# A change to a kernel

A Trainium2 kernel in Tile. Each change is traced through the code before it is run; then its result is given, and at the end why.

## The inputs

From the reference program:

~~~python
D_MODEL = 1024
BATCH = 1
SEQ = 512
DEPTH = 1
HEAD_DIM = 64
N_FOX_HEADS = 8
N_DIL_HEADS = 8
FOX_WIDTH = N_FOX_HEADS * HEAD_DIM
DIL_WIDTH = N_DIL_HEADS * HEAD_DIM
MIX_WIDTH = FOX_WIDTH + DIL_WIDTH
IN_WIDTH = 3 * FOX_WIDTH + N_FOX_HEADS + 3 * DIL_WIDTH
DILATION_PATTERNS = ((128, 1), (512, 4), (2048, 16))
Q_BLOCK = 128
RMS_EPS = 1e-6
NEG_INF = -1e30
PEER_HEADS = 8
PEER_NKEYS = 128
PEER_EXPERTS = PEER_NKEYS * PEER_NKEYS
PEER_TOPK = 16
PEER_QDIM = 256
PEER_HALF = PEER_QDIM // 2
PEER_CHUNK = 128
kernel_name = "hybrid_fox_dilated_peer_block"
_drawn_inputs = setup_inputs
def setup_inputs(seed: int = 0) -> dict:
    key = jax.random.key(seed)
    ks = jax.random.split(key, 14)
    f32 = jnp.float32
    sd = D_MODEL ** -0.5
    x = jax.random.normal(ks[0], (BATCH, SEQ, D_MODEL), f32)
    norm1_g = 1.0 + 0.05 * jax.random.normal(ks[1], (DEPTH, D_MODEL), f32)
    w_in = jnp.concatenate([
        sd * jax.random.normal(ks[2], (DEPTH, D_MODEL, 3 * FOX_WIDTH), f32),
        0.1 * sd * jax.random.normal(ks[3], (DEPTH, D_MODEL, N_FOX_HEADS), f32),
        sd * jax.random.normal(ks[4], (DEPTH, D_MODEL, 3 * DIL_WIDTH), f32),
    ], axis=-1)
    b_forget = 3.0 + 0.1 * jax.random.normal(ks[5], (DEPTH, N_FOX_HEADS), f32)
    w_out = MIX_WIDTH ** -0.5 * jax.random.normal(ks[6], (DEPTH, MIX_WIDTH, D_MODEL), f32)
    norm2_g = 1.0 + 0.05 * jax.random.normal(ks[7], (DEPTH, D_MODEL), f32)
    peer_wq = sd * jax.random.normal(ks[8], (DEPTH, D_MODEL, PEER_HEADS * PEER_QDIM), f32)
    peer_subkeys = PEER_HALF ** -0.5 * jax.random.normal(ks[9], (DEPTH, PEER_HEADS, 2, PEER_NKEYS, PEER_HALF), f32)
    peer_u = sd * jax.random.normal(ks[10], (DEPTH, PEER_EXPERTS, D_MODEL), f32)
    peer_v = (PEER_HEADS ** -0.5) * jax.random.normal(ks[11], (DEPTH, PEER_EXPERTS, D_MODEL), f32)
    normf_g = 1.0 + 0.05 * jax.random.normal(ks[12], (D_MODEL,), f32)
    return {"x": x, "norm1_g": norm1_g, "w_in": w_in, "b_forget": b_forget, "w_out": w_out,
            "norm2_g": norm2_g, "peer_wq": peer_wq, "peer_subkeys": peer_subkeys,
            "peer_u": peer_u, "peer_v": peer_v, "normf_g": normf_g}
def setup_inputs(seed=0):
    import zlib
    import numpy as np
    out = dict(_drawn_inputs(seed))
    spreads = {}
    factors = {'b_forget': 23.76}
    for name, (base, spread) in spreads.items():
        noise = np.random.default_rng([zlib.crc32(name.encode()), seed]).standard_normal(out[name].shape)
        drawn = base * np.exp(spread * noise) if base else spread * noise
        out[name] = __import__('jax').numpy.asarray(drawn.astype(out[name].dtype))
    for name, factor in factors.items():
        out[name] = (out[name] * factor).astype(out[name].dtype)
    return out
~~~

## The kernel

This version passes the check below. Parts that the changes do not touch are left out, as marked.

~~~python
import math
from contextlib import ExitStack, contextmanager
import numpy as np
import concourse.bass as bass
import concourse.tile as tile
from concourse import mybir
from concourse._compat import with_exitstack
F32 = mybir.dt.float32
F32R = mybir.dt.float32r
BF16 = mybir.dt.bfloat16
F16 = mybir.dt.float16
I32 = mybir.dt.int32
U32 = mybir.dt.uint32
AF = mybir.ActivationFunctionType
ALU = mybir.AluOpType
AX = mybir.AxisListType
PSUM = bass.MemoryType.PSUM
P = 128
T = 512
D = 1024
KC = D // P
TB = T // P
HD = 64
NH = 8
NHEAD = 8
TOPK = 16
HK = NHEAD * TOPK
NKEY = 128
DT = T - P
EPS = 1e-6
NEG = -1e30
SENT = -3.0e38
WC = 256
INV_SQRT2 = 1.0 / math.sqrt(2.0)
NB = 8
GT = 32
NG = DT // GT
GS = 2.0 ** 15
NPAIR = NKEY // 2
ET = mybir.EngineType
HP = 100
GF = 1.01
SPILL = 28
D0_SPILL = 4
RF = 1.04
RAWB = 2
HB = 4
SLOPES = [2.0 ** (-8.0 * (h + 1) / NH) for h in range(NH)]
D_GATHER = 2
CA, CB = 4, 12
NCAND = CA * TOPK + CB * 4
def merge(*streams):
    live = [[0.0, total, gen] for gen, total in streams]
    while live:
        s = min(live, key=lambda e: e[0] / e[1])
        try:
            s[0] += next(s[2])
        except StopIteration:
            live.remove(s)
@with_exitstack
def tile_kernel(ctx: ExitStack, tc: tile.TileContext, x, w_in, w_f, b_f, w_out, wq, skT, u, v, uT, g1, g2, g2r, gfr,
                cident, ciota, ciota16, cmask, cdist, cmult, csel, out):
    nc = tc.nc
    def pool(name, bufs=1, space=None, stack=ctx):
        kw = {"space": space} if space is not None else {}
        return stack.enter_context(tc.tile_pool(name=name, bufs=bufs, reuse_waits="tile", **kw))
    gdram = pool("gdram", space=bass.MemoryType.DRAM)
    Gd = gdram.tile([NG, P, NKEY * GT], F32, name="Gd")
    hres = gdram.tile([T, D], F32, name="hres")
    Hd = [gdram.tile([P, 2, DT], F32, name=f"Hd{n}") for n in range(SPILL)]
    cpool = pool("cpool")
    small = pool("small", bufs=2)
    keep = pool("keep")
    xh = keep.tile([P, KC, T], F32R, name="xh")
    xl = keep.tile([P, KC, T], F32R, name="xl")
    xn0 = keep.tile([P, D], F32, name="xn0")
    eidx = keep.tile([P, HK], I32, name="eidx")
    g0 = keep.tile([P, HK], F32, name="g0")
    wst = pool("wst", bufs=2)
    pj = pool("pj", bufs=2, space=PSUM)
    ident = cpool.tile([P, P], F32, name="ident")
    one = cpool.tile([P, 1], F32, name="one")
    identb = cpool.tile([P, P], BF16, name="identb")
    bft = cpool.tile([P, 1], F32, name="bft")
    iota = cpool.tile([P, NKEY], F16, name="iota")
    iota16 = cpool.tile([P, TOPK], BF16, name="iota16")
    def rstd_of(ss, n, name):
        var = small.tile([P, n], F32, name=name + "v")
        nc.vector.tensor_scalar(var, ss, 1.0 / D, EPS, op0=ALU.mult, op1=ALU.add)
        sq = small.tile([P, n], F32, name=name + "s")
        nc.scalar.activation(sq, var, AF.Sqrt)
        r = small.tile([P, n], F32, name=name + "r")
        nc.vector.reciprocal(r, sq)
        t = small.tile([P, n], F32, name=name + "t")
        nc.vector.scalar_tensor_tensor(t, r, -0.5, r, op0=ALU.mult, op1=ALU.mult)
        nc.vector.tensor_mul(t, t, var)
        r2 = small.tile([P, n], F32, name=name + "q")
        nc.vector.scalar_tensor_tensor(r2, t, 1.5, r, op0=ALU.add, op1=ALU.mult)
        return r2
    def warm(func, src):
        t = small.tile([P, 1], F32, name="warm")
        nc.scalar.activation(t, src, func)
    def split(hi, lo, src):
        nc.scalar.activation(hi, src, AF.Copy)
        nc.vector.tensor_sub(lo, src, hi.bitcast(F32))
    def normed(pp, sp, src, b0, ss, g, name, then=None):
        diag = sp.tile([P, 2, P], F32, name="diag", bufs=2)
        with tc.high_priority(offset=HP):
            r = rstd_of(ss, 2, name)
            at = nc.vector.tensor_tensor(diag, ident[:, None, :].to_broadcast([P, 2, P]), r[:, :, None].to_broadcast([P, 2, P]), ALU.mult)
        if then is not None:
            with behind(at):
                then()
        sl = slice(b0 * P, (b0 + 2) * P)
        for kc in range(KC):
            if kc % 2 == 0:
                pt = pp.tile([P, 2, 2, P], F32, name="xt")
            for e in range(2):
                nc.tensor.matmul(pt[:, kc % 2, e, :], src[:, e, kc * P:(kc + 1) * P], diag[:, e, :], start=True, stop=True)
            pf = pt[:, kc % 2].rearrange("p b t -> p (b t)")
            hi = nc.scalar.activation(xh[:, kc, sl], pf, AF.Copy, scale=g[:, kc:kc + 1])
            lo = nc.vector.scalar_tensor_tensor(xl[:, kc, sl], pf, g[:, kc:kc + 1], xh[:, kc, sl].bitcast(F32), op0=ALU.mult,
                                                op1=ALU.subtract)
        return r, at, (hi, lo)
    def mm3(ps, lhs, rhs):
        n = len(lhs)
        i = 0
        for (lh, ll), (rh, rl) in zip(lhs, rhs):
            for a, c in ((lh, rh), (lh, rl), (ll, rh)):
                nc.tensor.matmul(ps, a, c, start=(i == 0), stop=(i == 3 * n - 1))
                i += 1
    XT = [(xh[:, k, :], xl[:, k, :]) for k in range(KC)]
    XD = [(xh[:, k, P:], xl[:, k, P:]) for k in range(KC)]
    @contextmanager
    def behind(*insts):
        with ExitStack() as stack:
            for i in insts:
                stack.enter_context(tc.issue_after(getattr(i, "ins", i)))
            yield
    class Feed:
        def __init__(self, pl, items):
            self.pl, self.items, self.raw, self.parts, self.at = pl, items, {}, {}, 0
            for i in range(RAWB):
                self.load(i)
        def start(self):
            self.split(0)
            self.load(RAWB)
        def load(self, i):
            if i < len(self.items):
                src, blocks = self.items[i]
                self.raw[i] = raw = self.pl.tile([P, KC, WC], F32, name="wraw", bufs=RAWB)
                flat = raw.rearrange("p k n -> p (k n)")
                if not blocks and src.shape[-1] < KC * WC:
                    nc.sync.dma_start(flat[:, :src.shape[-1]], src)
                elif blocks:
                    nc.sync.dma_start(flat.rearrange("p (c f) -> p c f", c=2), src.rearrange("c p f -> p c f"))
                else:
                    nc.sync.dma_start(flat, src)
        def split(self, i):
            if i < len(self.items):
                hi = self.pl.tile([P, KC, WC], F32R, name="whi")
                lo = self.pl.tile([P, KC, WC], F32R, name="wlo")
                raw = self.raw.pop(i)
                src, blocks = self.items[i]
                if not blocks and src.shape[-1] < KC * WC:
                    hi, lo, raw = [t.rearrange("p k n -> p (k n)")[:, :KC * P].rearrange("p (k n) -> p k n", k=KC) for t in (hi, lo, raw)]
                with tc.high_priority(offset=HP) if HP and i > 1 else ExitStack():
                    split(hi, lo, raw)
                if blocks:
                    hi, lo = [t.rearrange("p k n -> p (k n)").rearrange("p (c k e) -> p c k e", c=2, k=KC) for t in (hi, lo)]
                self.parts[i] = hi, lo
        def get(self):
            i = self.at
            self.at += 1
            self.split(i + 1)
            self.load(i + 1 + RAWB)
            return self.parts.pop(i)
    def u_item(n):
        return uT[2 * n:2 * n + 2], True
    def cols(w, n):
        return [(w[0][:, k, n * P:(n + 1) * P], w[1][:, k, n * P:(n + 1) * P]) for k in range(KC)]
    def full(w):
        return [(w[0][:, k, :], w[1][:, k, :]) for k in range(KC)]
    def toks(m, b):
        return [(h[:, b * P:(b + 1) * P], l[:, b * P:(b + 1) * P]) for h, l in m]
# ... lines 186 to 191 left out
    with ExitStack() as st:
        hx = pool("hx", stack=st)
        h2 = [hx.tile([P, 2, D], F32, name="h2a")]
        abf = pool("abf", stack=st)
        maskb = abf.tile([P, P], BF16, name="maskb")
        ndist = abf.tile([P, TB, P], F32, name="ndist")
        sel = abf.tile([P, NH, P], BF16, name="sel")
        mult = abf.tile([P, TB, P], BF16, name="mult")
        cpart = abf.tile([P, T], BF16, name="cpart")
        qkv = pool("qkv", stack=st)
        qss = [qkv.tile([P, 2, 4, T], F32R, name=f"qs{i}") for i in range(2)]
        kTs = [qkv.tile([P, 4, T], F32R, name=f"kT{i}") for i in range(2)]
        vss = [qkv.tile([P, TB, WC], F32, name=f"vs{i}") for i in range(2)]
        with ExitStack() as s1:
            xp = pool("xsp", stack=s1)
            xs = [h2[0], xp.tile([P, 2, D], F32, name="xs")]
            fp = pool("fgp", stack=s1)
            xt = pool("xtp", bufs=6, space=PSUM, stack=s1)
            junk = [xp.tile([P, D], BF16, name=f"junk{e}") for e in range(2)]
            g1c = xp.tile([P, KC], F32, name="g1c")
# ... lines 212 to 223 left out
            ss = small.tile([P, TB], F32, name="n1ss")
# ... lines 225 to 229 left out
            with tc.manual_schedule(engines={ET.Pool}):
                first = nc.gpsimd.memset(cpart, 0.0)
                tc.add_manual_dep(first.ins, sums.ins.name, mybir.DependencyInfo(mybir.DependencyClass.Sync, mybir.DependencyReason.DATA),
# ... lines 233 to 239 left out
            pf = pj.tile([P, T], F32, name="pj")
# ... lines 241 to 244 left out
            dd, ln = [fp.tile([P, T], F32, name=n) for n in ("dd", "ln")]
# ... lines 246 to 250 left out
            def gates():
                nc.vector.tensor_scalar(dd, dd, -1.0, None, op0=ALU.add)
                is0 = fp.tile([P, T], F32, name="is0")
# ... lines 254 to 267 left out
                p1 = fp.tile([P, T], BF16, name="p1")
                nc.vector.tensor_scalar(p1, cum, -1.0, None, op0=ALU.mult)
                nc.vector.scalar_tensor_tensor(cum, cum, -1.0, p1, op0=ALU.mult, op1=ALU.subtract)
                p2 = fp.tile([P, T], BF16, name="p2")
# ... lines 272 to 277 left out
            def project(g):
                qs, kT, vs = qss[g % 2], kTs[g % 2], vss[g % 2]
                for kind in range(3):
                    w = feed.get()
                    for n in range(2):
                        ps = pj.tile([P, T], F32, name="pj")
# ... lines 284 to 305 left out
        mixh = mixp.tile([P, KC, T], F32R, name="mixh")
        mixl = mixp.tile([P, KC, T], F32R, name="mixl")
# ... lines 308 to 312 left out
        def scores(g, i, pr):
            qs, kT = qss[g % 2], kTs[g % 2]
            n = (i + 1) * P
            z = wk.tile([P, 2], F32, name="zs")
            rz = wk.tile([P, 2], F32, name="rz")
            res = []
            for e in range(2):
                h = 2 * pr + e
                s = pS.tile([P, T], F32, name="s")
                for part in range(2):
                    nc.tensor.matmul(s[:, :n], qs[:, part, h, i * P:n], kT[:, h, :n], start=(part == 0), stop=(part == 1 and g >= 2))
                m = wk.tile([P, 1], F32, name="m")
                p = wk.tile([P, T], F32, name="p", bufs=4)
# ... lines 326 to 343 left out
        def trans(i, p):
            n = (i + 1) * P
            t = pT.tile([P, T], F32, name="t")
            for j in range(i + 1):
                nc.tensor.transpose(t[:, j * P:(j + 1) * P], p[:, j * P:(j + 1) * P], ident)
            pt = wk.tile([P, T], F32, name="pt", bufs=4)
            nc.scalar.activation(pt[:, :n], t[:, :n], AF.Copy)
            return pt
        def attend(g):
# ... lines 353 to 356 left out
            for step in range(len(units) + 2):
# ... lines 358 to 361 left out
                if 0 <= step - 2 < len(units):
                    i, pr = units[step - 2]
                    pts = s2_.pop(step - 2)
                    if pr == 0:
                        o = pO.tile([P, 2, P], F32, name="o")
# ... lines 367 to 376 left out
        for g in range(4):
            if g < 3:
                merge((project(g + 1), 6.0), (attend(g), 10.0))
            else:
                merge((attend(g), 10.0))
        s3.close()
        hp = pool("hp", stack=st)
        h2.append(hp.tile([P, 2, D], F32, name="h2b"))
        for e in range(2):
            nc.sync.dma_start(h2[1][:, e, :], x[(2 + e) * P:(3 + e) * P, :])
        xt = pool("xtp2", bufs=6, space=PSUM, stack=st)
        g2b = hp.tile([P, D], F32, name="g2b")
        g2t = hp.tile([P, KC], F32, name="g2t")
        junk = [hp.tile([P, WC], F32, name=f"junk{e}") for e in range(2)]
        nc.scalar.dma_start(g2b, g2r)
        nc.scalar.dma_start(g2t, g2)
        MX = [(mixh[:, k, :], mixl[:, k, :]) for k in range(KC)]
        sq = small.tile([P, TB, D // WC], F32, name="sq")
        for c in range(D // WC):
            w = feed.get()
            sl = slice(c * WC, (c + 1) * WC)
            if c == D // WC - 1:
                warm(AF.Sqrt, sq[:, 0, c - 1:c])
            for b in range(0, TB, 2):
                ps = pj.tile([P, T], F32, name="pj").rearrange("p (b c) -> p b c", b=2)
                for e in range(2):
                    mm3(ps[:, e, :], toks(MX, b + e), full(w))
                hb = h2[b // 2]
                nc.vector.tensor_add(hb[:, :, sl], hb[:, :, sl], ps)
                nc.scalar.activation(junk[0], hb[:, 0, sl], AF.Square, accum_out=sq[:, b, c:c + 1])
                hs = hb[:, 1, sl]
                nc.vector.tensor_tensor_reduce(out=junk[1], in0=hs, in1=hs, scale=1.0, scalar=0.0, op0=ALU.mult, op1=ALU.add,
                                               accum_out=sq[:, b + 1, c:c + 1])
                if c == D // WC - 1:
                    ss = small.tile([P, 2], F32, name="n2ss")
                    nc.vector.tensor_reduce(ss, sq[:, b:b + 2, :], axis=AX.X, op=ALU.add)
                    rs, norm2, _ = normed(xt, hp, hb, b, ss, g2t, "n2")
                    if b == 0:
                        nc.vector.scalar_tensor_tensor(xn0, hb[:, 0, :], rs[:, 0:1], g2b, op0=ALU.mult, op1=ALU.mult)
        for b in range(2):
            nc.sync.dma_start(hres[2 * b * P:2 * (b + 1) * P, :].rearrange("(b p) d -> p b d", p=P), h2[b])
    rowp = pool("rowp", bufs=4)
    accp = pool("accp")
    acc = accp.tile([P, D], F32, name="acc")
    hid0 = accp.tile([P, HK], F32, name="hid0")
    a0 = accp.tile([P, HK], F32, name="a0")
    nc.gpsimd.memset(acc, 0.0)
    def gathers():
        rows = {}
        slots = [(u, k) for k in range(HK)] + [(v, k) for k in range(HK)]
        def issue(n):
            if n < len(slots):
                tab, k = slots[n]
                rows[n] = rowp.tile([P, D], F32, name="row")
                nc.gpsimd.indirect_dma_start(out=rows[n], out_offset=None, in_=tab,
                                             in_offset=bass.IndirectOffsetOnAxis(ap=eidx[:, k:k + 1], axis=0))
        for n in range(3):
            issue(n)
        for n, (tab, k) in enumerate(slots):
            issue(n + 3)
            t = rows.pop(n)
            if tab is u:
                nc.vector.tensor_tensor_reduce(out=t, in0=t, in1=xn0, scale=1.0, scalar=0.0, op0=ALU.mult,
                                               op1=ALU.add, accum_out=hid0[:, k:k + 1])
                if k % TOPK == TOPK - 1:
                    sl = slice(k - TOPK + 1, k + 1)
                    nc.scalar.activation(a0[:, sl], hid0[:, sl], AF.Gelu)
                    nc.vector.tensor_mul(a0[:, sl], a0[:, sl], g0[:, sl])
            else:
                nc.vector.scalar_tensor_tensor(acc, t, a0[:, k:k + 1], acc, op0=ALU.mult, op1=ALU.add)
            yield 1.0
    def take(gen, n):
        for _ in range(n):
            try:
                yield next(gen)
            except StopIteration:
                return
    def hidden(uu, c, out_):
        ps = pj.tile([P, T], F32, name="pj")
        mm3(ps[:, :DT], [(uu[0][:, c, k, :], uu[1][:, c, k, :]) for k in range(KC)], XD)
        nc.scalar.activation(out_, ps[:, :DT], AF.Gelu)
    with ExitStack() as st:
        hsp = pool("hsp", bufs=HB, stack=st)
        rq = pool("rq", stack=st)
        vv = [rq.tile([P, 2 * NHEAD, TOPK], F32, name=f"vv{b}") for b in range(TB)]
        ii = [rq.tile([P, 2 * NHEAD, TOPK], U32, name=f"ii{b}") for b in range(TB)]
        rp = pool("rp", bufs=2, stack=st)
        def spill(fd, n0, n1):
            for n in range(n0, n1):
                uu = fd.get()
                hs = hsp.tile([P, 2, DT], F32, name="hs")
                for c in range(2):
                    hidden(uu, c, hs[:, c, :])
                    yield 1.0
                nc.scalar.dma_start(Hd[n], hs)
        def top16(vals, idx, src, width, name):
            w = rp.tile([P, width], F32, name=name + "w")
            nc.vector.max(vals[:, 0:8], src)
            nc.vector.max_index(idx[:, 0:8], vals[:, 0:8], src)
            nc.vector.match_replace(w, vals[:, 0:8], src, SENT)
            nc.vector.max(vals[:, 8:16], w)
            nc.vector.max_index(idx[:, 8:16], vals[:, 8:16], w)
        with ExitStack() as s2:
            qp = pool("qp", bufs=2, stack=s2)
            skt = qp.tile([P, 2 * NHEAD, NKEY], F32, name="skt", bufs=1)
            nc.scalar.dma_start(skt, skT)
            pc = pool("pc", bufs=6, space=PSUM, stack=s2)
            def queries():
                pend = None
                for h in range(NHEAD + 1):
                    cur = None
                    if h < NHEAD:
                        with behind(*([norm2] if h == 0 else ())):
                            w = feed.get()
                        qT = qp.tile([P, 2, T], F32, name="qT")
                        pss = [pj.tile([P, T], F32, name="pj") for n in range(2)] if h == 0 else None
                        if h == 0:
                            for e in range(2):
                                sl = slice(e * T // 2, (e + 1) * T // 2)
                                for n in range(2):
                                    mm3(pss[n][:, sl], cols(w, n), [(hi[:, sl], lo[:, sl]) for hi, lo in XT])
                        for n in range(2):
                            ps = pss[n] if h == 0 else pj.tile([P, T], F32, name="pj")
                            if h > 0:
                                mm3(ps, cols(w, n), XT)
                            nc.scalar.activation(qT[:, n, :], ps, AF.Copy)
                            yield 1.0
                        cur = (h, qT)
                    if pend is not None:
                        ph_, qT_ = pend
                        for n in range(2):
                            hp_ = 2 * ph_ + n
                            ps = pc.tile([P, TB, NKEY], F32, name="psc")
# ... lines 510 to 517 left out
        with ExitStack() as s2:
# ... lines 519 to 523 left out
            def pairs(b):
                v4 = vv[b].rearrange("p (h two) k -> p h two k", two=2)
                cand = lp.tile([P, NHEAD, NCAND], F32, name="cand")
# ... lines 527 to 532 left out
                cs = lp.tile([P, NHEAD, TOPK], F32, name="cs")
                ci = lp.tile([P, NHEAD, TOPK], U32, name="ci")
# ... lines 535 to 537 left out
                gg = (g0 if b == 0 else lp.tile([P, HK], F32, name="gg")).rearrange("p (h k) -> p h k", k=TOPK)
                ex = lp.tile([P, NHEAD, TOPK], F32, name="ex")
                nc.vector.tensor_tensor(ex, cs, cs[:, :, 0:1].to_broadcast([P, NHEAD, TOPK]), ALU.subtract)
                cif = ci.rearrange("p h k -> p (h k)")
                di = lp.tile([P, 5, HK], U32, name="di")
# ... lines 543 to 547 left out
                df = lp.tile([P, 5, HK], F32, name="df")
                nc.vector.tensor_copy(df, di)
                iib = lp.tile([P, 2 * NHEAD, TOPK], BF16, name="iib")
                nc.vector.tensor_copy(iib, ii[b])
                yield 3.0
                nc.scalar.activation(ex, ex, AF.Exp)
                nc.vector.scalar_tensor_tensor(df[:, 2, :], df[:, 2, :], float(-3 * CA), df[:, 0, :], op0=ALU.add, op1=ALU.subtract)
                nc.vector.tensor_sub(df[:, 3, :], df[:, 3, :], df[:, 1, :])
                ms = df[:, 4, None, :].to_broadcast([P, 2, HK])
                nc.vector.tensor_tensor(df[:, 2:4, :], df[:, 2:4, :], ms, ALU.mult)
                ab = lp.tile([P, 2, HK, 2], BF16, name="ab")
                twice = [P, 2, HK, 2]
                nc.vector.tensor_tensor(ab, df[:, 0:2, :, None].to_broadcast(twice), df[:, 2:4, :, None].to_broadcast(twice), ALU.add)
                i4 = iib.rearrange("p (h two) k -> p h two k", two=2)
                res = lp.tile([P, 2, HK], F32, name="sel2")
                yield 1.5
                sm = lp.tile([P, NHEAD, 1], F32, name="sm")
                nc.vector.tensor_reduce(sm, ex, axis=AX.X, op=ALU.add)
                nc.vector.reciprocal(sm, sm)
                nc.vector.tensor_tensor(gg, ex, sm.to_broadcast([P, NHEAD, TOPK]), ALU.mult)
                yield 1.0
                eq = lp.tile([P, 2 * HK, TOPK], BF16, name="eq")
                pair = [P, 2 * HK, TOPK // 2, 2]
                nc.vector.tensor_tensor(eq.rearrange("p n (a two) -> p n a two", two=2),
                                        ab.rearrange("p s n two -> p (s n) two")[:, :, None, :].to_broadcast(pair),
                                        iota16.rearrange("p (a two) -> p a two", two=2)[:, None].to_broadcast(pair), ALU.is_equal)
                yield 2.4
                for two in range(2):
                    e4 = eq[:, two * HK:(two + 1) * HK, :].rearrange("p (h k) a -> p h k a", k=TOPK)
                    nc.vector.tensor_tensor(e4, e4, i4[:, :, two, None, :].to_broadcast([P, NHEAD, TOPK, TOPK]), ALU.mult)
                yield 2.4
                for half in (8, 4, 2):
                    nc.vector.tensor_add(eq[:, :, 0:half], eq[:, :, 0:half], eq[:, :, half:2 * half])
                nc.vector.tensor_add(res.rearrange("p s n -> p (s n)"), eq[:, :, 0], eq[:, :, 1])
                yield 2.6
                if b == 0:
                    nc.vector.scalar_tensor_tensor(eidx, res[:, 0, :], float(NKEY), res[:, 1, :], op0=ALU.mult, op1=ALU.add)
                    return
                pt = ptr.tile([P, 3, P], F32, name="ptr")
                for n, src in enumerate((res[:, 0, :], res[:, 1, :], gg.rearrange("p h k -> p (h k)"))):
                    nc.tensor.transpose(pt[:, n, :], src, ident)
                tri = lp.tile([P, 2, P, 2], F16, name="tri")
                trg = lp.tile([P, P], F32, name="trg")
                tg2 = lp.tile([P, 2, P, 2], F16, name="tg2")
                nc.scalar.activation(tri, pt[:, 0:2, :, None].to_broadcast([P, 2, P, 2]), AF.Copy)
                nc.scalar.activation(trg, pt[:, 2, :], AF.Copy, scale=GS)
                nc.scalar.activation(tg2[:, 0], trg[:, :, None].to_broadcast([P, P, 2]), AF.Copy)
                nc.vector.tensor_tensor(tg2[:, 1], trg[:, :, None].to_broadcast([P, P, 2]), tg2[:, 0], ALU.subtract)
                yield 2.0
                for t0 in range(0, P, NB):
                    yield from table(b, t0, tri, tg2)
            tab, work = {}, []
            def table(b, t0, tri, tg2):
                ts_ = slice(t0, t0 + NB)
                pair = [P, NB, NKEY // 2, 2]
                def pairs_of(t):
                    return t.rearrange("p t (i two) -> p t i two", two=2)
                ib = iota.rearrange("p (i two) -> p i two", two=2)[:, None].to_broadcast(pair)
                o2 = ohp.tile([P, NB, NKEY], F16, name="o2")
                nc.vector.tensor_tensor(pairs_of(o2), ib, tri[:, 1, ts_, None, :].to_broadcast(pair), ALU.is_equal)
                o1 = ohp.tile([P, NB, NKEY], F16, name="o1")
                nc.vector.tensor_tensor(pairs_of(o1), ib, tri[:, 0, ts_, None, :].to_broadcast(pair), ALU.is_equal)
                og = ohp.tile([P, 2, NB, NKEY], F16, name="og")
                for n in range(2):
                    nc.vector.tensor_tensor(pairs_of(og[:, n]), pairs_of(o1), tg2[:, n, ts_, None, :].to_broadcast(pair), ALU.mult)
                work.append([b, t0, o2, og, None])
                yield from advance()
            def advance():
                if len(work) > 2 or (work and work[0][4]):
                    b, t0, _, _, pgs = work.pop(0)
                    g = (b - 1) * (P // GT) + t0 // GT
                    if t0 % GT == 0:
                        tab[g] = gsp.tile([P, NKEY, GT], F32, name="gs")
                    for n, pg in enumerate(pgs):
                        q0 = t0 % GT + 4 * n
                        nc.scalar.activation(tab[g][:, :, q0:q0 + 4].rearrange("p i t -> p t i"), pg, AF.Copy, scale=1.0 / GS)
                    if t0 % GT == GT - NB:
                        nc.sync.dma_start(Gd[g], tab.pop(g).rearrange("p i t -> p (i t)"))
                for w in work[:-1] if len(work) > 1 else work:
                    if w[4] is None:
                        w[4] = []
                        for t4 in range(0, NB, 4):
                            pg = pgt.tile([P, 4, NKEY], F32, name="pg")
                            for tt in range(4):
                                for n in range(2):
                                    nc.tensor.matmul(pg[:, tt, :], w[2][:, t4 + tt, :], w[3][:, n, t4 + tt, :], start=(n == 0), stop=(n == 1))
                            w[4].append(pg)
                yield 2.8
            def gates3():
                for b in range(1, TB):
                    yield from pairs(b)
                while work:
                    yield from advance()
            L2 = 12.8 + 4.0 + 1.5 + 7.4
            merge((pairs(0), L2), (spill(feed, 0, D0_SPILL), 2.0 * D0_SPILL))
            ga = gathers()
            n1 = SPILL - D0_SPILL
            merge((gates3(), RF * 3 * (L2 + 1.0 + 2.8 * P // NB)), (spill(feed, D0_SPILL, SPILL), 2.0 * n1), (take(ga, D_GATHER), float(D_GATHER)))
    with ExitStack() as st:
        ep = pool("ep", bufs=2, stack=st)
        vrp = pool("vrp", bufs=2, stack=st)
        vp = pool("vp", bufs=3, stack=st)
        gtp = pool("gtp", bufs=2, stack=st)
        pa = pool("pa", space=PSUM, stack=st)
        oacc = [[pa.tile([P, 512], F32, name=f"oa{b}{d}") for d in range(2)] for b in range(TB - 1)]
        raws, vvs, gts, gas, aas = {}, {}, {}, {}, {}
        def load_v(i):
            if i < NPAIR:
                n = seq[i]
                raws[i] = vr = vrp.tile([P, 2, D], F32, name="vr")
                nc.sync.dma_start(vr, v[2 * n * P:2 * (n + 1) * P, :].rearrange("(c p) d -> p c d", p=P))
                if i % 2 == 0:
                    gt = gtp.tile([P, NG, 4, GT], F32, name="gt")
                    nc.sync.dma_start(gt.rearrange("p g c t -> p g (c t)"),
                                      Gd[:, :, 2 * n * GT:(2 * n + 4) * GT].rearrange("g p f -> p g f"))
                    gts[i] = gt[:, :, 0:2, :]
                    gts[i + 1] = gt[:, :, 2:4, :]
                gas[i] = ep.tile([P, 2, DT], F32, name="ga")
                if n < SPILL:
                    nc.sync.dma_start(gas[i], Hd[n])
        def split_v(i):
            if i < NPAIR:
                vvs[i] = vp.tile([P, 2, D], F32R, name="vh"), vp.tile([P, 2, D], F32R, name="vl")
                split(*vvs[i], raws.pop(i))
        def dense():
            load_v(0)
            load_v(1)
            for i in range(NPAIR + 1):
                if i < NPAIR:
                    gt, ga_ = gts.pop(i), gas.pop(i)
                    if seq[i] >= SPILL:
                        w = feed.get()
                        for c in range(2):
                            hidden(w, c, ga_[:, c, :])
                            yield 1.0
                    if i == 0:
                        split_v(0)
                    for c in range(2):
                        a = ga_[:, c, :].rearrange("p (g t) -> p g t", t=GT)
                        nc.vector.tensor_mul(a, gt[:, :, c, :], a)
                    ah = ep.tile([P, 2, DT], F32R, name="ah")
                    al = ep.tile([P, 2, DT], F32R, name="al")
                    split(ah, al, ga_)
                    aas[i] = ah, al
                    load_v(i + 2)
                    split_v(i + 1)
                if i > 0:
                    order = [(i - 1, c, b) for c in range(2) for b in range(TB - 1)]
                    if i == NPAIR - 1:
                        order = [e for e in order if e[2] < TB - 2]
                    elif i == NPAIR:
                        order = sorted(order + [(i - 2, c, TB - 2) for c in range(2)], key=lambda e: (e[2], e[0]))
                    halves = [(e, (0, 1)) for e in order if i < NPAIR or e[2] < TB - 2]
                    halves += [(e, (d,)) for d in range(2) for e in order if i == NPAIR and e[2] == TB - 2]
                    for j, ((n, c, b), ds) in enumerate(halves):
                        ah, al = aas[n]
                        vh, vl = vvs[n]
                        first_, last_ = (n == 0 and c == 0), (n == NPAIR - 1 and c == 1)
                        sl = slice(b * P, (b + 1) * P)
                        for w, m, s0, s1 in ((ah, vh, first_, False), (al, vh, False, False), (ah, vl, False, last_)):
                            for d in ds:
                                nc.tensor.matmul(oacc[b][d], w[:, c, sl], m[:, c, d * 512:(d + 1) * 512], start=s0, stop=s1)
                        if j % 3 == 2:
                            yield 1.0
        with tc.manual_schedule(engines={ET.DVE}):
            merge((dense(), 2.0 * (NPAIR - SPILL) + 2.0 * NPAIR), (ga, GF * (2.0 * HK - D_GATHER)))
        warm(AF.Sqrt, one)
        junk = vp.tile([P, 2, D], F32R, name="vh").bitcast(F32)[:, 0, :]
        gfb = vrp.tile([P, 2, D], F32, name="vr")[:, 0, :]
        nc.scalar.dma_start(gfb, gfr)
        rows = [rowp.tile([P, D], F32, name="row") for b in range(TB)]
        for b in range(TB):
            nc.sync.dma_start(rows[b], hres[b * P:(b + 1) * P, :])
        for b in range(TB):
            o, last, late = rows[b], b == TB - 1, b >= TB - 2
            with tc.high_priority(offset=2 * HP) if last else ExitStack():
                ss = small.tile([P, 2], F32, name="n3ss")
# ... lines 725 to 730 left out
                sm = small.tile([P, 1], F32, name="n3sm")
# ... lines 732 to 744 left out
def _chunks(w):
    k, n = w.shape
    return np.ascontiguousarray(w.reshape(KC, P, n // WC, WC).transpose(2, 1, 0, 3)).reshape(n // WC, P, KC * WC)
# ... lines 748 to 765 left out
_INS = ["x", "w_in", "w_f", "b_f", "w_out", "wq", "skT", "u", "v", "uT", "g1", "g2", "g2r", "gfr", "cident", "ciota",
        "ciota16", "cmask", "cdist", "cmult", "csel"]
def kernel(x, norm1_g, w_in, b_forget, w_out, norm2_g, peer_wq, peer_subkeys, peer_u, peer_v, normf_g):
# ... lines 769 to 774 left out
    F = 512
# ... lines 776 to 799 left out
    for name in _INS:
        t = m[name]
        arrays[f"in_{name}_dram"] = t
        args.append(nc.dram_tensor(f"in_{name}_dram", t.shape, mybir.dt.from_np(t.dtype), kind="ExternalInput").ap())
    args.append(nc.dram_tensor("out_0_dram", (T, D), F32, kind="ExternalOutput").ap())
# ... lines 805 to 809 left out
~~~

## The check

Each version is built for the chip and then run in the instruction-level simulator with its race detector on. The run must end, and the outputs must be finite and agree with the reference within bounds. A version can fail by a data race, a semaphore race, a deadlock, NaN or inf, wrong values, a read of memory that it has not written, or a refusal by the build. The simulator fills memory that was never written with NaN and refuses most reads of bytes that still belong to an earlier tile. Tile gives a tile its slot at its first write; tiles of one tag take their slots in the order in which the code first writes them, while other ready work may be reordered; a deadlock over slots is found when the kernel is built.

## Change 1, to the kernel above

~~~diff
--- before.py
+++ after.py
@@ -27,24 +27,26 @@
 HK = NHEAD * TOPK
 NKEY = 128
 DT = T - P
+GT = 32
+DH = DT - GT
 EPS = 1e-6
 NEG = -1e30
 SENT = -3.0e38
 WC = 256
 INV_SQRT2 = 1.0 / math.sqrt(2.0)
 NB = 8
-GT = 32
 NG = DT // GT
 GS = 2.0 ** 15
 NPAIR = NKEY // 2
 ET = mybir.EngineType
 HP = 100
 GF = 1.01
-SPILL = 28
+SPILL = 34
 D0_SPILL = 4
+D1_SPILL = 4
 RF = 1.04
 RAWB = 2
-HB = 4
+HB = 3
 SLOPES = [2.0 ** (-8.0 * (h + 1) / NH) for h in range(NH)]
 D_GATHER = 2
 CA, CB = 4, 12
@@ -67,7 +69,8 @@
     gdram = pool("gdram", space=bass.MemoryType.DRAM)
     Gd = gdram.tile([NG, P, NKEY * GT], F32, name="Gd")
     hres = gdram.tile([T, D], F32, name="hres")
-    Hd = [gdram.tile([P, 2, DT], F32, name=f"Hd{n}") for n in range(SPILL)]
+    xqd = gdram.tile([GT, D], F32, name="xqd")
+    Hd = [gdram.tile([P, 2, DH], F32, name=f"Hd{n}") for n in range(SPILL)]
     cpool = pool("cpool")
     small = pool("small", bufs=2)
     keep = pool("keep")
@@ -130,7 +133,7 @@
                 nc.tensor.matmul(ps, a, c, start=(i == 0), stop=(i == 3 * n - 1))
                 i += 1
     XT = [(xh[:, k, :], xl[:, k, :]) for k in range(KC)]
-    XD = [(xh[:, k, P:], xl[:, k, P:]) for k in range(KC)]
+    XD = [(xh[:, k, P + GT:], xl[:, k, P + GT:]) for k in range(KC)]
     @contextmanager
     def behind(*insts):
         with ExitStack() as stack:
@@ -413,6 +416,11 @@
                     rs, norm2, _ = normed(xt, hp, hb, b, ss, g2t, "n2")
                     if b == 0:
                         nc.vector.scalar_tensor_tensor(xn0, hb[:, 0, :], rs[:, 0:1], g2b, op0=ALU.mult, op1=ALU.mult)
+                        for d in range(2):
+                            sd = slice(d * 512, (d + 1) * 512)
+                            xq = hp.tile([GT, 512], F32, name="xq")
+                            nc.vector.scalar_tensor_tensor(xq, hb[0:GT, 1, sd], rs[0:GT, 1:2], g2b[0:GT, sd], op0=ALU.mult, op1=ALU.mult)
+                            nc.scalar.dma_start(xqd[:, sd], xq)
         for b in range(2):
             nc.sync.dma_start(hres[2 * b * P:2 * (b + 1) * P, :].rearrange("(b p) d -> p b d", p=P), h2[b])
     rowp = pool("rowp", bufs=4)
@@ -453,18 +461,28 @@
                 return
     def hidden(uu, c, out_):
         ps = pj.tile([P, T], F32, name="pj")
-        mm3(ps[:, :DT], [(uu[0][:, c, k, :], uu[1][:, c, k, :]) for k in range(KC)], XD)
-        nc.scalar.activation(out_, ps[:, :DT], AF.Gelu)
+        mm3(ps[:, :DH], [(uu[0][:, c, k, :], uu[1][:, c, k, :]) for k in range(KC)], XD)
+        nc.scalar.activation(out_, ps[:, :DH], AF.Gelu)
     with ExitStack() as st:
         hsp = pool("hsp", bufs=HB, stack=st)
         rq = pool("rq", stack=st)
         vv = [rq.tile([P, 2 * NHEAD, TOPK], F32, name=f"vv{b}") for b in range(TB)]
         ii = [rq.tile([P, 2 * NHEAD, TOPK], U32, name=f"ii{b}") for b in range(TB)]
+        NS = P // GT
+        xnq = rq.tile([P, D], F32, name="xnq")
+        eq4 = rq.tile([P, HK // NS], I32, name="eq4")
+        hq4 = rq.tile([P, HK // NS], F32, name="hq4")
+        gq = rq.tile([GT, HK], F32, name="gq")
+        aq = rq.tile([P, HK], F32, name="aq")
+        trq = rq.tile([P, 2, GT, 2], F16, name="trq")
+        nc.gpsimd.memset(aq, 0.0)
+        for s_ in range(NS):
+            nc.scalar.dma_start(xnq[s_ * GT:(s_ + 1) * GT, :], xqd)
         rp = pool("rp", bufs=2, stack=st)
         def spill(fd, n0, n1):
             for n in range(n0, n1):
                 uu = fd.get()
-                hs = hsp.tile([P, 2, DT], F32, name="hs")
+                hs = hsp.tile([P, 2, DH], F32, name="hs")
                 for c in range(2):
                     hidden(uu, c, hs[:, c, :])
                     yield 1.0
@@ -583,6 +601,12 @@
                 if b == 0:
                     nc.vector.scalar_tensor_tensor(eidx, res[:, 0, :], float(NKEY), res[:, 1, :], op0=ALU.mult, op1=ALU.add)
                     return
+                if b == 1:
+                    nq = HK // NS
+                    for s_ in range(NS):
+                        nc.vector.scalar_tensor_tensor(eq4[s_ * GT:(s_ + 1) * GT, :], res[0:GT, 0, s_ * nq:(s_ + 1) * nq], float(NKEY),
+                                                       res[0:GT, 1, s_ * nq:(s_ + 1) * nq], op0=ALU.mult, op1=ALU.add)
+                    nc.vector.tensor_copy(gq, gg[0:GT].rearrange("p h k -> p (h k)"))
                 pt = ptr.tile([P, 3, P], F32, name="ptr")
                 for n, src in enumerate((res[:, 0, :], res[:, 1, :], gg.rearrange("p h k -> p (h k)"))):
                     nc.tensor.transpose(pt[:, n, :], src, ident)
@@ -593,35 +617,76 @@
                 nc.scalar.activation(trg, pt[:, 2, :], AF.Copy, scale=GS)
                 nc.scalar.activation(tg2[:, 0], trg[:, :, None].to_broadcast([P, P, 2]), AF.Copy)
                 nc.vector.tensor_tensor(tg2[:, 1], trg[:, :, None].to_broadcast([P, P, 2]), tg2[:, 0], ALU.subtract)
+                if b == 1:
+                    nc.vector.tensor_copy(trq, tri[:, :, 0:GT, :])
+                parts[b] = tri, tg2
                 yield 2.0
-                for t0 in range(0, P, NB):
-                    yield from table(b, t0, tri, tg2)
+            parts = {}
+            def tables(b):
+                for t0 in range(GT if b == 1 else 0, P, NB):
+                    yield from table((b - 1) * P + t0, t0, *parts[b], F16, 1.0 / GS)
+            def gatherq():
+                rows = {}
+                def issue(k):
+                    if k < HK // NS:
+                        rows[k] = rowp.tile([P, D], F32, name="row")
+                        nc.gpsimd.indirect_dma_start(out=rows[k], out_offset=None, in_=u,
+                                                     in_offset=bass.IndirectOffsetOnAxis(ap=eq4[:, k:k + 1], axis=0))
+                for k in range(3):
+                    issue(k)
+                for k in range(HK // NS):
+                    issue(k + 3)
+                    t = rows.pop(k)
+                    nc.vector.tensor_tensor_reduce(out=t, in0=t, in1=xnq, scale=1.0, scalar=0.0, op0=ALU.mult,
+                                                   op1=ALU.add, accum_out=hq4[:, k:k + 1])
+                    yield 1.0
+            def tableq():
+                nq = HK // NS
+                for s_ in range(NS):
+                    nc.vector.tensor_copy(aq[0:GT, s_ * nq:(s_ + 1) * nq], hq4[s_ * GT:(s_ + 1) * GT, :])
+                nc.scalar.activation(aq[0:GT], aq[0:GT], AF.Gelu)
+                nc.vector.tensor_mul(aq[0:GT], aq[0:GT], gq)
+                pt = ptr.tile([P, 3, P], F32, name="ptr")
+                nc.tensor.transpose(pt[:, 0, :], aq, ident)
+                tra = lp.tile([P, GT], F32, name="tra")
+                tq3 = lp.tile([P, 3, GT, 2], BF16, name="tq3")
+                nc.scalar.activation(tra, pt[:, 0, 0:GT], AF.Copy)
+                twice = [P, GT, 2]
+                nc.vector.tensor_copy(tq3[:, 0], tra[:, :, None].to_broadcast(twice))
+                for n in range(2):
+                    nc.vector.tensor_sub(tra, tra, tq3[:, n, :, 0])
+                    nc.vector.tensor_copy(tq3[:, n + 1], tra[:, :, None].to_broadcast(twice))
+                yield 3.0
+                for t0 in range(0, GT, NB):
+                    yield from table(t0, t0, trq, tq3, BF16, 1.0)
             tab, work = {}, []
-            def table(b, t0, tri, tg2):
+            def table(tok, t0, tri, tg, dtype, scale):
                 ts_ = slice(t0, t0 + NB)
                 pair = [P, NB, NKEY // 2, 2]
+                nparts = tg.shape[1]
                 def pairs_of(t):
                     return t.rearrange("p t (i two) -> p t i two", two=2)
                 ib = iota.rearrange("p (i two) -> p i two", two=2)[:, None].to_broadcast(pair)
-                o2 = ohp.tile([P, NB, NKEY], F16, name="o2")
+                o2 = ohp.tile([P, NB, NKEY], F16, name="o2").bitcast(dtype)
                 nc.vector.tensor_tensor(pairs_of(o2), ib, tri[:, 1, ts_, None, :].to_broadcast(pair), ALU.is_equal)
-                o1 = ohp.tile([P, NB, NKEY], F16, name="o1")
+                o1 = ohp.tile([P, NB, NKEY], F16, name="o1").bitcast(dtype)
                 nc.vector.tensor_tensor(pairs_of(o1), ib, tri[:, 0, ts_, None, :].to_broadcast(pair), ALU.is_equal)
-                og = ohp.tile([P, 2, NB, NKEY], F16, name="og")
-                for n in range(2):
-                    nc.vector.tensor_tensor(pairs_of(og[:, n]), pairs_of(o1), tg2[:, n, ts_, None, :].to_broadcast(pair), ALU.mult)
-                work.append([b, t0, o2, og, None])
+                og = ohp.tile([P, 2, NB, NKEY], F16, name="og").bitcast(dtype)
+                og = [og[:, 0], og[:, 1]] + ([lp.tile([P, NB, NKEY], dtype, name="og3")] if nparts > 2 else [])
+                for n in range(nparts):
+                    nc.vector.tensor_tensor(pairs_of(og[n]), pairs_of(o1), tg[:, n, ts_, None, :].to_broadcast(pair), ALU.mult)
+                work.append([tok, scale, o2, og, None, nparts])
                 yield from advance()
             def advance():
                 if len(work) > 2 or (work and work[0][4]):
-                    b, t0, _, _, pgs = work.pop(0)
-                    g = (b - 1) * (P // GT) + t0 // GT
-                    if t0 % GT == 0:
+                    tok, scale, _, _, pgs, _ = work.pop(0)
+                    g = tok // GT
+                    if tok % GT == 0:
                         tab[g] = gsp.tile([P, NKEY, GT], F32, name="gs")
                     for n, pg in enumerate(pgs):
-                        q0 = t0 % GT + 4 * n
-                        nc.scalar.activation(tab[g][:, :, q0:q0 + 4].rearrange("p i t -> p t i"), pg, AF.Copy, scale=1.0 / GS)
-                    if t0 % GT == GT - NB:
+                        q0 = tok % GT + 4 * n
+                        nc.scalar.activation(tab[g][:, :, q0:q0 + 4].rearrange("p i t -> p t i"), pg, AF.Copy, scale=scale)
+                    if tok % GT == GT - NB:
                         nc.sync.dma_start(Gd[g], tab.pop(g).rearrange("p i t -> p (i t)"))
                 for w in work[:-1] if len(work) > 1 else work:
                     if w[4] is None:
@@ -629,20 +694,25 @@
                         for t4 in range(0, NB, 4):
                             pg = pgt.tile([P, 4, NKEY], F32, name="pg")
                             for tt in range(4):
-                                for n in range(2):
-                                    nc.tensor.matmul(pg[:, tt, :], w[2][:, t4 + tt, :], w[3][:, n, t4 + tt, :], start=(n == 0), stop=(n == 1))
+                                for n in range(w[5]):
+                                    nc.tensor.matmul(pg[:, tt, :], w[2][:, t4 + tt, :], w[3][n][:, t4 + tt, :], start=(n == 0), stop=(n == w[5] - 1))
                             w[4].append(pg)
                 yield 2.8
             def gates3():
-                for b in range(1, TB):
+                yield from tables(1)
+                for b in range(2, TB):
                     yield from pairs(b)
+                    yield from tables(b)
+                yield from tableq()
                 while work:
                     yield from advance()
             L2 = 12.8 + 4.0 + 1.5 + 7.4
             merge((pairs(0), L2), (spill(feed, 0, D0_SPILL), 2.0 * D0_SPILL))
+            n1 = D0_SPILL + D1_SPILL
+            merge((pairs(1), L2 + 2.0), (spill(feed, D0_SPILL, n1), 2.0 * D1_SPILL))
             ga = gathers()
-            n1 = SPILL - D0_SPILL
-            merge((gates3(), RF * 3 * (L2 + 1.0 + 2.8 * P // NB)), (spill(feed, D0_SPILL, SPILL), 2.0 * n1), (take(ga, D_GATHER), float(D_GATHER)))
+            merge((gates3(), RF * (2 * L2 + 7.0 + 3 * 2.8 * P // NB)), (spill(feed, n1, SPILL), 2.0 * (SPILL - n1)), (gatherq(), 1.2 * HK / NS),
+                  (take(ga, D_GATHER), float(D_GATHER)))
     with ExitStack() as st:
         ep = pool("ep", bufs=2, stack=st)
         vrp = pool("vrp", bufs=2, stack=st)
@@ -662,7 +732,7 @@
                                       Gd[:, :, 2 * n * GT:(2 * n + 4) * GT].rearrange("g p f -> p g f"))
                     gts[i] = gt[:, :, 0:2, :]
                     gts[i + 1] = gt[:, :, 2:4, :]
-                gas[i] = ep.tile([P, 2, DT], F32, name="ga")
+                gas[i] = ep.tile([P, 2, DH], F32, name="ga")
                 if n < SPILL:
                     nc.sync.dma_start(gas[i], Hd[n])
         def split_v(i):
@@ -683,11 +753,11 @@
                     if i == 0:
                         split_v(0)
                     for c in range(2):
-                        a = ga_[:, c, :].rearrange("p (g t) -> p g t", t=GT)
-                        nc.vector.tensor_mul(a, gt[:, :, c, :], a)
+                        a = gt[:, 1:, c, :]
+                        nc.vector.tensor_mul(a, a, ga_[:, c, :].rearrange("p (g t) -> p g t", t=GT))
                     ah = ep.tile([P, 2, DT], F32R, name="ah")
                     al = ep.tile([P, 2, DT], F32R, name="al")
-                    split(ah, al, ga_)
+                    split(*[t.rearrange("p c (g t) -> p c g t", t=GT) for t in (ah, al)], gt.rearrange("p g c t -> p c g t"))
                     aas[i] = ah, al
                     load_v(i + 2)
                     split_v(i + 1)
~~~

### Trace

1. Hunks in order.
- Constants: `GT` moves up, `DH` = 384 − 32 = 352, `SPILL` 34, `D1_SPILL` 4, `HB` 3.
- DRAM: new `xqd` [32, 1024]; `Hd` rows become [128, 2, 352].
- `XD` starts at token 160.
- Norm-2 block: new tag `xq` [32, 512] in `hp`, stored to `xqd`.
- `hidden`: PSUM `pj` columns 0:352.
- Pool `rq`: new `xnq`, `eq4`, `hq4`, `gq`, `aq`, `trq`; memset of `aq`; four loads into `xnq`; `hs` shrinks.
- `pairs(1)`: writes `eq4`, `gq`, `trq`; tables split off through `parts`; new `tables`, `gatherq` (tag `row`), `tableq` (tags `ptr`, `tra`, `tq3`); `table` gains dtype, scale and tag `og3`.
- `advance`: indexes by `tok`, two or three matmuls per group; `gates3` and the merges are rearranged.
- Dense phase: `ga` has 352 columns; the product goes into `gt`; `split` reads `gt`.

2. Left out: the pools `lp`, `ohp`, `gsp`, `ptr`, `pgt` (lines 519 to 523), `seq`, and parts of `pairs`; their depths and the SBUF total cannot be formed.

3. `xq`. `hb[0:GT, 1, sd]` is tokens 128..159, `rs[0:GT, 1:2]` their rstd, and `g2b` is loaded before. All inputs start at partition 0. The second `xq` reuses the slot after the first store, which waits on its own producer. The two stores cover all 1024 columns of `xqd`; the four loads fill partitions 0, 32, 64, 96 of `xnq`.

4. `eq4`. `nq` = 32. Trip 0 writes partitions 0:32 from `res[0:32, 0, 0:32]` and `res[0:32, 1, 0:32]`; trip 1 writes partitions 32:64 from columns 32:64; trip 3 writes partitions 96:128 from columns 96:128. Is the partition shift legal? The Trainium skill, in "VectorE: DVE Perf Modes", states that the back end compares the start partitions of the SBUF inputs of such an instruction, and the hang concerns two inputs in different quadrants. Both inputs start at partition 0. The same page's model of held instructions treats the output quadrant as tracked separately from the inputs. Each access is 32 partitions from a quadrant start. The largest index is 127·128 + 127 = 16383, exact in fp32 and inside `u`.

5. `gatherq` and `aq`. Partition s·32 + t, column k gathers slot s·32 + k of token 128 + t, and `xnq` holds that token there. Trips k = 0..31 write every column of `hq4`. `tableq` copies `hq4[s*32:(s+1)*32]` to `aq[0:32, s*32:(s+1)*32]`, undoing the layout. Rows 32:128 of `aq` are zero from the memset, so the full transpose reads only written bytes.

6. Is `tableq` traced after the last write of `hq4`? `gatherq` has total 1.2·32 = 38.4 but yields only 32, so its progress never exceeds 0.833. The total of `gates3` is 1.04·(51.4 + 7 + 134.4) = 200.5. Before `tableq` it yields 44 tables × 2.8 = 123.2 (12 + 16 + 16), plus two `pairs` with visible yields 3 + 1.5 + 1 + 2.4 + 2.4 + 2.6 + 2 = 14.9 each. The visible sum is 153, or 0.763, and `gatherq` needs its trip 32 picked at progress 31/38.4 = 0.807. The gap is resolved by `L2` = 12.8 + 4 + 1.5 + 7.4 = 25.7: the visible yields up to the `b == 0` return make 12.9, which leaves 12.8 for the unprinted lines. With them the sum is 123.2 + 55.4 = 178.6, or 0.89, above 0.833. `gatherq` then ends first. The margin needs only about 4.5 of the 12.8 per call.

7. Tag `row`, four slots, now two streams. All start at progress 0 and `min` takes them in list order. `gatherq` first: allocates q0..q3, traces the read of q0. Then `take(ga, 2)`: `issue(0..3)` allocates r0..r3, then reads r0. Slots at that point: q1, q2, q3 are held with no reader traced; q0's slot frees after its reduce and goes to r0, since tiles of a tag are first written in code order.

8. Continuing the count. r1 needs a slot. r0 frees after its reduce, which needs `eidx` and `xn0` only; q1, q2, q3 free after reduces that need only their gathers. This merge is not under `manual_schedule`, so ready vector work may be reordered ahead of trace order. So q1..q3 and r0 can all be read and freed, and r1, r2, r3 take slots. Write order goes on q4, q5, ...; r1's reader comes at the second take, when other streams pass 0.5, along with `issue(4)`.

9. The second take reads r1 and allocates r4. The third `next` ends `take`. Held until the dense phase: r2, r3, r4. Their readers are traced in the dense merge. r2 and r3 hold two slots from early on; r1 is freed once its ready reduce is scheduled. q4..q19 cycle through two slots. r4 is written near q19, and then q20..q31 have at least one slot: each q is written, read, freed. Progress continues provided the scheduler runs each reduce when ready, which depends on nothing later.

10. Could the dense-phase reads block or be needed earlier? They run under `tc.manual_schedule(engines={ET.DVE})` in trace order after the routing work; q31 completes with one free slot, so they are not needed earlier. Taken as one sequence over all engines, trace order would stall: at step 7, r1 is written before the reads of r0, q1, q2 and q3 are traced, and it needs one of them freed; r2 then needs another. The build therefore depends on vector reads running ahead of gathers that are traced earlier, which Tile allows. No cycle is certain: every reduce depends only on an earlier write of the tag.

11. `parts[1]`: `tri`, `tg2` of b = 1 are read by `tables(1)` before `pairs(2)` allocates anew. `trq` and `gq` keep copies in `rq` for `tableq`. Pending `work` entries hold `o2` and `og` as before; `og3` sits in `lp`. With one slot, the second `og3` write waits on matmuls traced in the first call's own `advance`, before that write.

12. `table` for group 0. `o2`, `o1`, `og` are bitcast to BF16, same size; both matmul operands are BF16; 0/1 masks times BF16 parts are exact, and three parts carry about 24 bits. Each `pg[:, tt, :]` group finishes its three matmuls before the next `start`, which clears bits, not data. Tokens: `tables(1)` gives tok 32..120 (g 1..3), b = 2 gives 128..248 (g 4..7), b = 3 gives g 8..11, `tableq` g 0. All 12 `Gd` groups are stored. The final drain pops each entry once `w[4]` is set.

13. Dense phase. `gt[:, 1:, c, :]` is [128, 11, 32], matching 352 columns, token 160 onward. Group 0 already holds gate × gelu. `split` writes all [2, 12, 32] of `ah`, `al`. Trips i and i + 1 use disjoint halves `0:2` and `2:4` of one tile. `load_v(i + 2)` follows as before. The feed list is unprinted; `SPILL` changes only where items are consumed if built from `seq`.

14. Weighing. No printed line gives a certain fault. The riskiest new access is the read of `hq4` in `tableq`, closed by the total `1.2 * HK / NS` against the count in step 6. Next comes the shared `row` tag, where steps 8 to 10 leave one free slot, then SBUF growth of roughly 8 KiB per partition against a smaller `hsp`. The forecast is a pass, with a slot deadlock at build as the main alternative.

Verdict before the run: it passes the check (chance of passing: 62 in 100).

### Result

The version passed the check. It also gave the right result on a Trainium2 chip.

## Why change 1 passed

A near version read memory that it had not written, or went out of bounds:

~~~text
RuntimeError: Attempt to read data for sbuf tensor eq4_3190 (id: 401) accessed memory that's potentially conflicting with
  - qs1_136 (line 204, id: 24)
~~~

From that version to this one:

~~~diff
--- before.py
+++ after.py
@@ -44,4 +44,5 @@
 SPILL = 34
 D0_SPILL = 4
+D1_SPILL = 4
 RF = 1.04
 RAWB = 2
@@ -619,7 +620,10 @@
                 if b == 1:
                     nc.vector.tensor_copy(trq, tri[:, :, 0:GT, :])
+                parts[b] = tri, tg2
                 yield 2.0
+            parts = {}
+            def tables(b):
                 for t0 in range(GT if b == 1 else 0, P, NB):
-                    yield from table((b - 1) * P + t0, t0, tri, tg2, F16, 1.0 / GS)
+                    yield from table((b - 1) * P + t0, t0, *parts[b], F16, 1.0 / GS)
             def gatherq():
                 rows = {}
@@ -696,6 +700,8 @@
                 yield 2.8
             def gates3():
-                for b in range(1, TB):
+                yield from tables(1)
+                for b in range(2, TB):
                     yield from pairs(b)
+                    yield from tables(b)
                 yield from tableq()
                 while work:
@@ -703,7 +709,8 @@
             L2 = 12.8 + 4.0 + 1.5 + 7.4
             merge((pairs(0), L2), (spill(feed, 0, D0_SPILL), 2.0 * D0_SPILL))
+            n1 = D0_SPILL + D1_SPILL
+            merge((pairs(1), L2 + 2.0), (spill(feed, D0_SPILL, n1), 2.0 * D1_SPILL))
             ga = gathers()
-            n1 = SPILL - D0_SPILL
-            merge((gates3(), RF * 3 * (L2 + 1.0 + 2.8 * P // NB) + 3.0), (spill(feed, D0_SPILL, SPILL), 2.0 * n1), (gatherq(), 1.2 * HK / NS),
+            merge((gates3(), RF * (2 * L2 + 7.0 + 3 * 2.8 * P // NB)), (spill(feed, n1, SPILL), 2.0 * (SPILL - n1)), (gatherq(), 1.2 * HK / NS),
                   (take(ga, D_GATHER), float(D_GATHER)))
     with ExitStack() as st:
~~~

The fragile place is the first read of `eq4`. In `merge` every stream starts at progress 0 and `min` takes them in list order. `gatherq` therefore gets its first `next` right after one step of `gates3` and one of `spill`, and at once traces four gathers with `ap=eq4[:, k:k + 1]`. Dependencies follow trace order, so the writes of `eq4` must already be traced. The line `merge((pairs(1), L2 + 2.0), (spill(feed, D0_SPILL, n1), 2.0 * D1_SPILL))` secures this: `merge` runs `pairs(1)` to its end, including the four writes under `if b == 1`, before `gatherq` starts.

In the near version `gates3` began with `for b in range(1, TB): yield from pairs(b)`, in the same merge as `gatherq`. Its first step stops no later than `yield 3.0`, well before the `eq4` writes. The gather then read bytes that no write had claimed for `eq4`. The message names `eq4_3190` against `qs1_136`, a tile of the closed `qkv` pool. The message does not name the reader; the gather in `gatherq` is the only printed read of `eq4`.

The rule comes from the code of `merge` and the message: a read traced before the tile's first write meets an earlier tile's bytes, as here, or bytes never written. `eidx` is protected the same way by the earlier merge of `pairs(0)`.

The trace in hindsight. The forecast was right, but no step checked the risk the near version shows: that the `eq4` writes precede the first gather. Steps 4 and 5 checked layout, and step 14 ranked `hq4` first. Step 6 holds in "about 4.5 of the 12.8 per call": trip 32 is traced once `gates3` passes 31/38.4, which needs 161.9 against 153 visible. Step 9 is false in "r4 is written near q19": the second take, at progress 0.5, comes after twenty trips of `gatherq`, which have issued up to q22. Step 6 inferred 12.8 from `L2` for left-out lines; steps 11 and 13 rested on unprinted `lp` depth and feed list. The pass settles the `row` slot, `og3` and SBUF doubts.

To carry over. When a new generator joins a `merge` and reads a tile on its first step, check that the writer of that tile is traced before that step, for example in an earlier, finished merge, since every stream is started at progress 0.
